# A change to a kernel

A Trainium2 kernel in raw Bass. Each change is traced through the code before it is run; then its result is given, and at the end why.

## The inputs

From the reference program:

~~~python
D_MODEL = 1024
BATCH = 1
SEQ = 1024
DEPTH = 1
CHUNK = 64
HEAD_DIM = 64
NORM_EPS = 1e-6
SB_HEADS = 4
SB_BLOCK = 128
SWA_HEADS = 4
SWA_KV_HEADS = 2
SWA_GROUP = SWA_HEADS // SWA_KV_HEADS
SWA_WINDOW = 128
SWA_WINDOW_CHUNKS = SWA_WINDOW // CHUNK
GLA_HEADS = 4
GLA_DK = 64
GLA_DV = 128
GLA_GATE_RANK = 16
GLA_GATE_TAU = 16.0
SB_W = SB_HEADS * HEAD_DIM
SWA_QW = SWA_HEADS * HEAD_DIM
SWA_KVW = SWA_KV_HEADS * HEAD_DIM
GLA_KW = GLA_HEADS * GLA_DK
GLA_VW = GLA_HEADS * GLA_DV
MIX_W = SB_W + SWA_QW + GLA_VW
IN_SPLITS = (SB_W, SB_W, SB_W, SWA_QW, SWA_KVW, SWA_KVW, GLA_KW, GLA_KW, GLA_VW, GLA_VW, GLA_GATE_RANK)
IN_W = sum(IN_SPLITS)
PEER_HEADS = 8
PEER_KEYS = 128
PEER_EXPERTS = PEER_KEYS * PEER_KEYS
PEER_DQ = 256
PEER_TOPK = 16
PEER_TOKEN_BLOCK = 128
kernel_name = "hybrid_sb_swa_gla_peer_trunk"
F32 = jnp.float32
_drawn_inputs = setup_inputs
def setup_inputs(seed: int = 0) -> dict:
    key = jax.random.key(seed)
    ks = jax.random.split(key, 20)
    n = jax.random.normal
    L, D = DEPTH, D_MODEL
    return {
        "x": n(ks[0], (BATCH, SEQ, D), F32),
        "c": n(ks[1], (BATCH, D), F32),
        "w_ada": n(ks[2], (L, D, 6 * D), F32) * (0.3 * D ** -0.5),
        "b_ada": n(ks[3], (L, 6 * D), F32) * 0.01,
        "g_norm_mix": 1.0 + 0.02 * n(ks[4], (L, D), F32),
        "w_in": n(ks[5], (L, D, IN_W), F32) * D ** -0.5,
        "g_q": 1.0 + 0.02 * n(ks[6], (L, HEAD_DIM), F32),
        "g_k": 1.0 + 0.02 * n(ks[7], (L, HEAD_DIM), F32),
        "sinks": 0.5 * n(ks[8], (L, SWA_HEADS), F32),
        "w_gla_a": n(ks[9], (L, GLA_GATE_RANK, GLA_KW), F32) * GLA_GATE_RANK ** -0.5,
        "b_gla_a": 0.01 * n(ks[10], (L, GLA_KW), F32),
        "g_mix_out": 1.0 + 0.02 * n(ks[11], (L, MIX_W), F32),
        "w_out": n(ks[12], (L, MIX_W, D), F32) * MIX_W ** -0.5,
        "g_norm_ffn": 1.0 + 0.02 * n(ks[13], (L, D), F32),
        "w_peer_q": n(ks[14], (L, D, PEER_HEADS * PEER_DQ), F32) * D ** -0.5,
        "peer_keys": n(ks[15], (L, 2, PEER_KEYS, PEER_DQ // 2), F32) * (PEER_DQ // 2) ** -0.5,
        "peer_u": n(ks[16], (L, PEER_EXPERTS, D), F32) * D ** -0.5,
        "peer_v": n(ks[17], (L, PEER_EXPERTS, D), F32),
    }
def setup_inputs(seed=0):
    import zlib
    import numpy as np
    out = dict(_drawn_inputs(seed))
    spreads = {}
    factors = {'b_ada': 3.414,
     'g_norm_mix': 6.988,
     'g_q': 8.0,
     'g_k': 8.0,
     'sinks': 8.0,
     'w_gla_a': 3.623,
     'b_gla_a': 64.0,
     'g_mix_out': 21.594,
     'g_norm_ffn': 26.198}
    for name, (base, spread) in spreads.items():
        noise = np.random.default_rng([zlib.crc32(name.encode()), seed]).standard_normal(out[name].shape)
        drawn = base * np.exp(spread * noise) if base else spread * noise
        out[name] = __import__('jax').numpy.asarray(drawn.astype(out[name].dtype))
    for name, factor in factors.items():
        out[name] = (out[name] * factor).astype(out[name].dtype)
    return out
~~~

## The kernel

This version passes the check below. Parts that the changes do not touch are left out, as marked.

~~~python
from contextlib import ExitStack
import numpy as np
import concourse.bass as bass
from concourse import mybir
F32 = mybir.dt.float32
F32R = mybir.dt.float32r
BF16 = mybir.dt.bfloat16
U32 = mybir.dt.uint32
ALU = mybir.AluOpType
ACT = mybir.ActivationFunctionType
AX = mybir.AxisListType
LINE = 512
P = 128
T = 1024
NT = T // P
D = 1024
KD = D // P
HALF = 512
EPS = 1e-6
HD = 64
H = 4
DV = 128
# ... lines 23 to 25 left out
TAU = 16.0
# ... lines 27 to 32 left out
TMW = 256
# ... lines 34 to 37 left out
NA = 4
NB_TILES = NT - NA
TA = NA * P
TBD = NB_TILES * P
# ... lines 42 to 44 left out
        self.eng, self.sem, self.n = eng, sem, 0
# ... lines 46 to 59 left out
def allocators(nc, ctx):
    def sb(name, shape, dt=F32):
        return ctx.enter_context(nc.sbuf_tensor(name, shape, dt, align_bytes=LINE if dt is F32R else 32))
    def ps(name, shape, dt=F32):
        return ctx.enter_context(nc.psum_tensor(name, shape, dt))
# ... lines 65 to 68 left out
class Norm:
    def __init__(self, nc, ctx, k, src, which, hi, lo, tag):
        sb, ps, sem = allocators(nc, ctx)
        self.nc, self.k, self.src, self.which, self.hi, self.lo = nc, k, src, which, hi, lo
# ... lines 73 to 80 left out
        self.turned = ps(tag + "turned", [P, 2, KD, P])
# ... lines 82 to 86 left out
    def columns(self, parts, n):
        per = NT // len(parts)
        return parts[n // per][:, :, n % per * P:(n % per + 1) * P]
    def load(self, sp, n):
        if n >= 4:
            sp.wait_ge(self.normed, n - 3)
        sp.dma_start(self.x[:, n % 4], self.src[n * P:(n + 1) * P, :]).then_inc(self.x_in[n % 4], 16)
    def deviation(self, act, n):
# ... lines 95 to 100 left out
        self.nc.scalar.activation(self.std[:, n:n + 1], self.ssq[:, n:n + 1], ACT.Sqrt, bias=self.eps[:, 0:1],
                                  scale=1.0 / D).then_inc(self.std_ready, 1)
    def split_high(self, act, n):
        act.wait_ge(self.full_ready, n + 1)
        self.nc.scalar.activation(self.columns(self.hi, n), self.full[:, n % 2], ACT.Copy).then_inc(self.hi_ready, 1)
# ... lines 106 to 125 left out
    def split_low(self, pool, n):
        pool.wait_ge(self.hi_ready, n + 1)
        self.nc.gpsimd.tensor_tensor(self.columns(self.lo, n), self.full[:, n % 2],
                                     self.columns(self.hi, n).bitcast(F32), ALU.subtract).then_inc(self.lo_ready, 1)
# ... lines 130 to 154 left out
def adaln_and_norm(nc, k, d, constants, hi, lo):
    with ExitStack() as ctx:
        sb, ps, sem = allocators(nc, ctx)
        norm = Norm(nc, ctx, k, d["x"], 0, (hi,), (lo,), "n1_")
        HJ = KD // 2
        BUF = 4
# ... lines 161 to 169 left out
        w_in = [sem(f"ada_w_in{b}") for b in range(BUF)]
        const_in, c_in, small_in, c_sig_ready, c_ready, row_ready, row_taken, vec = map(sem, (
# ... lines 172 to 253 left out
def project_in(nc, k, d, hi, lo, fm, tm, wide_row):
    with ExitStack() as ctx:
        sb, ps, sem = allocators(nc, ctx)
        raw = sb("w_in_raw", [P, 2, KD * TMW])
        whi = sb("w_in_hi", [P, 2, KD * TMW], F32R)
        wlo = sb("w_in_lo", [P, KD * TMW], F32R)
# ... lines 260 to 278 left out
        ada_used, row_ready, row_taken, vec, act_vec = map(sem, (
# ... lines 280 to 287 left out
        PAIRS = NTM // 2
# ... lines 289 to 325 left out
        with nc.Block(no_gpsimd_drain=True) as block:
# ... lines 327 to 352 left out
            def _(act):
# ... lines 354 to 357 left out
                def exponentials(g):
# ... lines 359 to 362 left out
                    nc.scalar.activation(decay[:, g].rearrange("p (t n) -> p t n", t=NT), ends, ACT.Exp,
                                         scale=1.0 / TAU).then_inc(e_ready, 1)
# ... lines 365 to 542 left out
def stick_breaking(nc, k, d, fm, tm, o, w_out, clear):
    HQ = NT // 2
    PAIRS = H // 2
    units = [(pair, half, j) for pair in range(PAIRS) for half in (1, 0) for j in range(HQ * half + HQ - 1, -1, -1)]
# ... lines 547 to 564 left out
    with ExitStack() as ctx:
        sb, ps, sem = allocators(nc, ctx)
# ... lines 567 to 583 left out
        with nc.Block(no_gpsimd_drain=True) as block:
# ... lines 585 to 720 left out
            def _(pool):
# ... lines 722 to 726 left out
                def scale(m, part):
# ... lines 728 to 767 left out
            def _(act):
# ... lines 769 to 778 left out
                for u in range(len(units)):
# ... lines 780 to 786 left out
                    if u == SQRT_AT:
                        act.wait_ge(eps_ready, 1)
                        act.wait_ge(summed, NT)
                        nc.scalar.activation(std[:, :, H:2 * H], ssq[:, :, H:2 * H], ACT.Sqrt, bias=eps[:, 0:1],
                                             scale=1.0 / HD)
                        nc.scalar.activation(std[:, :, 2 * H:], ssq[:, :, 2 * H:], ACT.Sqrt, bias=eps[:, 0:1],
                                             scale=1.0 / DV).then_inc(rooted, 1)
                        load_exp_and_ln(nc)
                act.wait_ge(head_summed, 2 * H - 1)
                nc.scalar.activation(std[:, :, 0:H], ssq[:, :, 0:H], ACT.Sqrt, bias=eps[:, 0:1],
                                     scale=1.0 / HD).then_inc(head_rooted, 1)
def sliding_window(nc, k, d, tm, o):
    W2 = 2 * P
    with ExitStack() as ctx:
        sb, ps, sem = allocators(nc, ctx)
# ... lines 802 to 814 left out
        raw = ps("sw_raw", [P, H, W2])
        turned = ps("sw_turned", [P, 2 * H, P])
# ... lines 817 to 941 left out
def gated_linear(nc, k, d, fm, tm, decays, o, clear):
    with ExitStack() as ctx:
        sb, ps, sem = allocators(nc, ctx)
# ... lines 945 to 961 left out
        gl_in, kend_ready, kt_ready, k_ready, upd_ready, state_ready, score_ready, att_ready, out_ready, out_taken, \
            zeroed, square_ready, ssq_ready, std_ready, rstd_ready, qk_steps = map(sem, (
# ... lines 964 to 968 left out
        with nc.Block() as block:
# ... lines 970 to 989 left out
            def _(pe):
# ... lines 991 to 1004 left out
                def scores(m):
# ... lines 1006 to 1012 left out
                    mm.then_inc(score_ready, 1)
# ... lines 1014 to 1042 left out
            def _(act):
                for g in range(2):
                    act.wait_ge(kt_ready, g + 1)
                    nc.scalar.activation(kend[:, :, g * P:(g + 1) * P], big[:, g].rearrange("p (t c) -> p t c", t=NT),
                                         ACT.Copy).then_inc(k_ready, 1)
                act.wait_ge(ssq_ready, NT)
                nc.scalar.activation(ssq[:], ssq[:], ACT.Sqrt, bias=eps[:, 0:1], scale=1.0 / HD).then_inc(std_ready, 1)
                for m in range(NT):
                    act.wait_ge(out_ready, m + 1)
                    nc.scalar.activation(o[:, m, 512:T].rearrange("p (g r c) -> p r g c", g=2, r=2), out, ACT.Copy).then_inc(out_taken, 1)
            @block.vector
            def _(dve):
# ... lines 1055 to 1079 left out
                for m in range(NT):
# ... lines 1081 to 1086 left out
                    dve.wait_ge(score_ready, m + 1)
# ... lines 1088 to 1091 left out
def split_in_place(nc, ctx, name, shape, side="left"):
    start = -(-nc.sbuf_base // LINE) * LINE
    raw = ctx.enter_context(nc.sbuf_tensor(name, shape, F32, side=side, align_bytes=LINE))
    low = nc.alloc_sbuf_tensor_at(name + "_low", shape, F32R, offset=nc.sbuf_top if side == "right" else start)
    return raw, low
# ... lines 1097 to 1100 left out
        sb, _, sem = allocators(nc, ctx)
# ... lines 1102 to 1113 left out
class OutWeights:
    def __init__(self, d, first, arrived):
        self.d, self.first, self.arrived = d, first, arrived
# ... lines 1117 to 1123 stand in the diff
        PIECES = 4
        KQ = KD // PIECES
        hi = sb("po_hi", [P, 2, KD, P], F32R)
# ... lines 1127 to 1139 stand in the diff
            = map(sem, ("po_turned_ready", "po_hi_ready", "po_lo_ready", "po_whi_ready", "po_wlo_ready", "po_y_ready",
                        "po_gated_ready", "po_x1_ready", "po_stored", "n2_ssq_ready", "n2_std_ready", "n2_rstd_ready",
                        "n2_normed", "n2_turned_ready", "n2_full_ready", "n2_hi_ready", "n2_lo_ready", "n2_eps_ready"))
        units = [(s, 2 * p + b) for p in range(NT // 2) for s in range(2) for b in range(2)]
        ends = [units.index((1, t)) for t in range(NT)]
        def rows(a, t):
            return a[t * P:(t + 1) * P, :]
        def columns(parts, t):
            return parts[t // NA][:, :, t % NA * P:(t % NA + 1) * P]
        def slot(t):
            return x[:, t % SLOTS]
        def blocks(t):
            return x[:, t % SLOTS].rearrange("p (k c) -> p k c", k=KD)
        with nc.Block(no_gpsimd_drain=True) as block:
            @block.sync
            def _(sp):
                w_out.load(sp, 1, raw[1])
                for t in range(NT):
# ... lines 1158 to 1164 stand in the diff
                    pool.wait_ge(x1_ready, ends[t] + 1)
                    pool.dma_start(rows(x1, t), o[:, t]).then_inc(stored, 16)
                def split_low(t):
                    pool.wait_ge(hi2_ready, t + 1)
# ... lines 1169 to 1178 stand in the diff
                def split_w(s, q):
# ... lines 1180 to 1186 stand in the diff
                        act.wait_ge(y_ready, ends[t - 2] + 1)
                    nc.scalar.activation(hi[:, t % 2], turned[:, t % 2], ACT.Copy).then_inc(hi_ready, 1)
                def deviation(t):
                    act.wait_ge(x1_ready, ends[t] + 1)
                    nc.scalar.activation(slot(t), o[:, t], ACT.Square, accum_out=ssq[:, t:t + 1]).then_inc(ssq_ready, 1)
                    act.wait_ge(ssq_ready, t + 1)
                    nc.scalar.activation(std[:, t:t + 1], ssq[:, t:t + 1], ACT.Sqrt, bias=eps[:, 0:1],
                                         scale=1.0 / D).then_inc(std_ready, 1)
                def modulated_high(t):
                    act.wait_ge(full_ready, t + 1)
                    nc.scalar.activation(columns(his, t), blocks(t), ACT.Copy).then_inc(hi2_ready, 1)
                split_w(0, 0)
                split_high(0)
                for q in range(1, PIECES):
                    split_w(0, q)
                split_high(1)
                for q in range(PIECES):
                    split_w(1, q)
                act.wait_ge(eps_ready, 1)
                for p in range(0, NT, 2):
# ... lines 1207 to 1212 stand in the diff
                        deviation(t)
                modulated_high(NT - 2)
                modulated_high(NT - 1)
            @block.vector
            def _(dve):
# ... lines 1218 to 1224 stand in the diff
                    if t >= 2:
                        dve.wait_ge(y_ready, ends[t - 2] + 1)
                    nc.vector.tensor_tensor(lo[:, t % 2], turned[:, t % 2], hi[:, t % 2].bitcast(F32),
                                            ALU.subtract).then_inc(lo_ready, 1)
                def residual(n):
                    s, t = units[n]
                    at = slice(s * HALF, (s + 1) * HALF)
                    dve.wait_ge(y_ready, n + 1)
                    nc.vector.tensor_tensor(o[:, t, at], y[:, n % 2], k.gate1[:, at], ALU.mult).then_inc(gated_ready, 1)
                    dve.wait_ge(gated_ready, n + 1)
                    dve.wait_ge(x_in[t % SLOTS], 16 * (t // SLOTS + 1))
                    nc.vector.tensor_tensor(o[:, t, at], o[:, t, at], x[:, t % SLOTS, at], ALU.add).then_inc(x1_ready, 1)
                def normalise(t):
                    dve.wait_ge(std_ready, t + 1)
                    nc.vector.reciprocal(rstd[:, t:t + 1], std[:, t:t + 1]).then_inc(rstd_ready, 1)
                    dve.wait_ge(rstd_ready, t + 1)
                    nc.vector.tensor_scalar(slot(t), o[:, t], rstd[:, t:t + 1], None, ALU.mult).then_inc(normed, 1)
# ... lines 1242 to 1248 stand in the diff
                split_w(0, 0)
                split_low(0)
                for q in range(1, PIECES):
                    split_w(0, q)
                split_low(1)
                for q in range(PIECES):
                    split_w(1, q)
                for p in range(0, NT, 2):
# ... lines 1257 to 1260 left out
                    for b in range(2):
                        residual(2 * p + 2 + b)
                        if p + b + 2 < NT:
                            split_low(p + b + 2)
# ... lines 1265 to 1270 stand in the diff
                    if t >= 2:
                        pe.wait_ge(lo_ready, t - 1)
                    for j in range(KD):
                        mm = nc.tensor.transpose(turned[:, t % 2, j], o[:, t, j * P:(j + 1) * P], k.ident[:])
# ... lines 1275 to 1284 stand in the diff
                for n, (s, t) in enumerate(units):
                    if s == 0:
                        pe.wait_ge(lo_ready, t + 1)
                    if n >= 2:
                        pe.wait_ge(gated_ready, n - 1)
# ... lines 1290 to 1296 stand in the diff
                    mm.then_inc(y_ready, 1)
                    if s == 0:
                        if t + 2 < NT:
                            turn(t + 2)
# ... lines 1301 to 1307 stand in the diff
    def __init__(self, nc, ctx, d, hi, lo, acts, tag, inputs):
        sb, ps, sem = allocators(nc, ctx)
        self.nc, self.src, self.hi, self.lo, self.acts = nc, d["peer_u"], hi, lo, acts
        self.u, self.uhi, self.ulo = inputs.u, inputs.uhi, inputs.ulo
        self.out = sb(tag + "act", [P, 2, TA])
        self.ps = ps(tag + "dots", [P, 2, TA])
# ... lines 1314 to 1317 left out
    def load(self, sp, n, c):
        src = self.src[n] if isinstance(n, int) else self.src[bass.ds(n, 1)].rearrange("a p k i -> (a p) k i")
        sp.dma_start(self.u[:, c], src).then_inc(self.u_in[c], 16)
    def load_first(self, sp):
        self.load(sp, 0, 0)
        self.load(sp, 1, 1)
    def load_and_store(self, sp, n, c, more):
        if more:
            sp.wait_ge(self.ulo_ready, n + 1)
            self.load(sp, n + 2, c)
# ... lines 1328 to 1333 left out
    def split_high(self, act, n, c, turn, first):
        act.wait_ge(self.u_in[c], 16 * turn + 16)
        if not first:
            act.wait_ge(self.dots_ready, n - 1)
        self.nc.scalar.activation(self.uhi[:, c], self.u[:, c], ACT.Copy).then_inc(self.uhi_ready, 1)
    def split_low(self, dve, n, c, first):
        dve.wait_ge(self.uhi_ready, n + 1)
        if not first:
            dve.wait_ge(self.dots_ready, n - 1)
        for kk in (slice(0, KD // 2), slice(KD // 2, KD)):
            last = self.nc.vector.scalar_tensor_tensor(self.ulo[:, c, kk], self.uhi[:, c, kk].bitcast(F32), -1.0,
                                                       self.u[:, c, kk], ALU.mult, ALU.add)
        last.then_inc(self.ulo_ready, 1)
# ... lines 1347 to 1350 left out
        for kk in range(KD):
# ... lines 1352 to 1355 left out
        for kk in range(KD):
# ... lines 1357 to 1359 left out
    def gelu(self, act, n, c, turn, first):
# ... lines 1361 to 1363 left out
        self.nc.scalar.activation(self.out[:, c], self.ps[:, c], ACT.Gelu).then_inc(self.gelu_ready, 1)
class ExpertInputs:
    def __init__(self, nc, ctx, d):
        sem = allocators(nc, ctx)[2]
        def sb(name, shape, dt=F32):
            return ctx.enter_context(nc.sbuf_tensor(name, shape, dt, side="right", align_bytes=LINE if dt is F32R else 32))
# ... lines 1370 to 1385 left out
    def high_u(self, act, c, turn):
        act.wait_ge(self.u_in[c], 16 * turn + 16)
        self.nc.scalar.activation(self.uhi[:, c], self.u[:, c], ACT.Copy).then_inc(self.uhi_ready, 1)
    def low_u(self, dve, n, c):
        dve.wait_ge(self.uhi_ready, n + 1)
        for kk in (slice(0, KD // 2), slice(KD // 2, KD)):
# ... lines 1392 to 1397 left out
class RouteInputs:
    def __init__(self, nc, ctx, d):
# ... lines 1400 to 1410 stand in the diff
    WIDE = ROWS * TOPK
    CAND = WIDE + (TOPK - ROWS) * SHORT
    assert all((a + 1) * (b + 1) > TOPK for a in range(ROWS, TOPK) for b in range(SHORT, TOPK))
    LOWEST = -3.0e38
# ... lines 1415 to 1420 stand in the diff
        dense_gate = sb("ro_dense_gate", [P, NB_TILES, P])
# ... lines 1422 to 1429 stand in the diff
        top = sb("ro_top", [P, 2, NT, TOPK])
        top_at = sb("ro_top_at", [P, 2, NT, TOPK], U32)
# ... lines 1432 to 1440 left out
        pick = sb("ro_pick", [P, NT, TOPK, TOPK], BF16)
        equal = sb("ro_equal", [P, PH * TOPK * TOPK])
# ... lines 1443 to 1452 stand in the diff
        gate_placed = [sem(f"ro_gate_placed{t}") for t in range(NB_TILES)]
        stream.stores = [(a, 16 * KEYS // 2) for a in ahead.stored]
        TAIL = range(PH * PER_HEAD, KEYS)
        with nc.Block(no_gpsimd_drain=True) as block:
            @block.sync
            def _(sp):
# ... lines 1459 to 1462 left out
                sp.wait_ge(lo_ready, 2)
                sp.dma_start(raw[:], d["w_peer_q"][1]).then_inc(w_in, 16)
                chunks(0)
                with sp.Fori(1, PH - 1) as h:
                    sp.wait_ge(lo_ready, 2 * h + 2)
                    sp.dma_start(raw[:], d["w_peer_q"][bass.ds(h + 1, 1)].rearrange("a p b k c -> (a p) b k c")).then_inc(w_in, 16)
# ... lines 1469 to 1479 left out
            def _(pool):
                elements = scratch[:].rearrange("a i t -> (a i t)").unsqueeze(1)
                places = dense_place[:].rearrange("p q t -> p (q t)")
                def split(h, p):
                    pool.wait_ge(hi_ready, 2 * h + p + 1)
                    nc.gpsimd.tensor_tensor(wlo[:, p], raw[:, p], whi[:, p].bitcast(F32),
                                            ALU.subtract).then_inc(lo_ready, 1)
                def place_gates(h):
# ... lines 1488 to 1491 left out
                    for q in range(TOPK * h, TOPK * h + TOPK):
                        for t in range(NB_TILES):
                            i = q * NB_TILES + t
                            nc.gpsimd.indirect_dma_start(
# ... lines 1496 to 1503 stand in the diff
                            split(h + 1, p)
                    if h:
# ... lines 1506 to 1508 left out
                    pool.wait_ge(gate_placed[t], 16 * P)
            @block.tensor
# ... lines 1511 to 1528 stand in the diff
                    pe.wait_ge(qT_ready, 2 * h + p + 1)
                    if not first or p:
                        pe.wait_ge(score_ready, 2 * h + p)
                    for t in range(NT):
                        mm = nc.tensor.matmul(s_ps[:, t], qT[:, p, t * P:(t + 1) * P], keys[:, p],
                                              start=True, stop=True)
                    mm.then_inc(s_ready, 1)
# ... lines 1536 to 1538 left out
                def head(h, first):
                    queries(h, 0, first)
                    if not first:
                        dots(h, 0, first)
                    queries(h, 1, first)
# ... lines 1544 to 1555 left out
            def _(act):
                def split(h, p):
                    act.wait_ge(w_in, 16 * h + 16)
                    nc.scalar.activation(whi[:, p], raw[:, p], ACT.Copy).then_inc(hi_ready, 1)
                def head(h, first, last):
                    def queries(p):
# ... lines 1562 to 1568 stand in the diff
                            act.wait_ge(score_used, h)
                        nc.scalar.activation(score[:, p], s_ps[:], ACT.Copy).then_inc(score_ready, 1)
                    def chunks(pair):
                        for c in range(2):
                            n, turn = PER_HEAD * h + 2 * pair + c, PER_HEAD // 2 * h + pair
                            ahead.gelu(act, n, c, turn, first and pair == 0)
                            ahead.split_high(act, n + 2, c, turn + 1, False)
                    for p in range(2):
                        queries(p)
                        if not last:
                            split(h + 1, p)
# ... lines 1580 to 1585 left out
                    scores(1)
                    for pair in range(0 if first else 2, PER_HEAD // 2):
                        chunks(pair)
# ... lines 1589 to 1596 stand in the diff
                with act.Fori(1, PH - 1) as h:
                    head(h, False, False)
                head(PH - 1, False, True)
                for n in TAIL:
                    ahead.gelu(act, n, n % 2, n // 2, False)
                    if n + 2 < KEYS:
                        ahead.split_high(act, n + 2, n % 2, n // 2 + 1, False)
# ... lines 1604 to 1608 left out
            def _(dve):
                def gates(h, link, low_half):
                    dve.wait_ge(exp_ready, h + 1)
# ... lines 1612 to 1614 left out
                    nc.vector.scalar_tensor_tensor(dense_expert[:, :, at], second_key[:, NA:, at], float(KEYS),
                                                   first_key[:, NA:, at], ALU.mult, ALU.add)
# ... lines 1617 to 1621 left out
                    if h == 0:
                        nc.vector.tensor_copy(dense_gate[:, :, at], gate[:, NA:, at]).then_inc(dense_ready, 1)
# ... lines 1624 to 1634 left out
                    nc.vector.tensor_tensor(dense_gate[:, :, at], gate[:, NA:, at], before[:], ALU.add).then_inc(dense_ready, 1)
                def head(h, first, final=False):
# ... lines 1637 to 1661 left out
                    dve.wait_ge(score_ready, 2 * h + 2)
# ... lines 1663 to 1665 left out
                    nc.vector.tensor_copy(top_key[:], top_at[:]).then_inc(score_used, 1)
# ... lines 1667 to 1679 left out
                    nc.vector.tensor_tensor(shifted[:], best[:], best[:, :, 0:1].to_broadcast([P, NT, TOPK]),
                                            ALU.subtract).then_inc(shifted_ready, 1)
# ... lines 1682 to 1697 left out
                def link(ins):
                    links[0] += 1
                    ins.then_inc(vec, 1)
                    dve.wait_ge(vec, links[0])
                    dve.nop(nofuse=True)
                dve.wait_ge(const_in, 32)
# ... lines 1704 to 1727 left out
def experts(nc, k, d, hi, lo, total, scratch, acts, sparse, x1, result, stream):
# ... lines 1729 to 1735 left out
    with ExitStack() as ctx:
        sb, ps, sem = allocators(nc, ctx)
# ... lines 1738 to 1741 left out
        whi = sb("ex_whi", [P, 2, 2, TBD], F32R)
        wlo = sb("ex_wlo", [P, 2, 2, TBD], F32R)
# ... lines 1744 to 1755 left out
        vhi_ready, vlo_ready, dots_ready, gelu_ready, weighted, whi_ready, wlo_ready, \
            y_ready, y_added, held_ready, pick_weighted, row_added, prod_ready = map(sem, (
# ... lines 1758 to 1763 left out
        which = sparse.row[:].rearrange("p q t -> p (q t)")
# ... lines 1765 to 1772 left out
        with nc.Block(no_gpsimd_drain=True) as block:
# ... lines 1774 to 1871 left out
            def _(act):
# ... lines 1873 to 1875 left out
                def multiply(s, b, j, first):
# ... lines 1877 to 1881 left out
                    nc.scalar.activation(prod[:, h], ring[:, i, h * HALF:(h + 1) * HALF], ACT.Copy,
                                         scale=present[:, b, i:i + 1]).then_inc(prod_ready, 1)
                stream.high_u(act, 1, 0)
                stream.stores_done(act)
                def stage(s, b, first, last):
# ... lines 1887 to 1891 left out
                    for c in range(2):
# ... lines 1893 to 1906 left out
                        nc.scalar.activation(whi[:, b, c], dots[:, c], ACT.Copy).then_inc(whi_ready, 1)
# ... lines 1908 to 1912 left out
            def _(dve):
# ... lines 1914 to 1918 left out
                def add(s, n, first):
                    dst = total[:, NA + (HELD + n) // 2, n % 2 * HALF:(n % 2 + 1) * HALF]
                    dve.wait_ge(y_ready, ADDED * s + n + 1)
# ... lines 1922 to 1934 left out
                def low_weights(s, b, c):
                    dve.wait_ge(whi_ready, 2 * s + c + 1)
                    low_part(wlo[:, b, c], whi[:, b, c], dots[:, c]).then_inc(wlo_ready, 1)
# ... lines 1938 to 1941 left out
                def add_row(s, j, first):
# ... lines 1943 to 1947 left out
                    else:
                        dve.wait_ge(row_added, 2 * PER * s + j - 2 * NA + 1)
                        nc.vector.tensor_tensor(total[:, t, at], total[:, t, at], prod[:, h], ALU.add).then_inc(row_added, 1)
                stream.low_u(dve, 1, 1)
                def stage(s, b, first, last):
# ... lines 1953 to 1962 left out
                    for c in range(2):
                        n = 2 * s + c
                        if not first:
                            dve.wait_ge(y_ready, ADDED * s - ADDED)
# ... lines 1967 to 2014 left out
class Sparse:
    def __init__(self, nc, ctx):
        def sb(name, shape, dt=F32):
            return ctx.enter_context(nc.sbuf_tensor(name, shape, dt, side="right"))
# ... lines 2019 to 2022 left out
def trunk(nc, d, out):
    TAKEN.clear()
    x1 = nc.dram_tensor("x1_scratch", [T, D], F32)
    gates = nc.dram_tensor("gate_scratch", [KEYS, P, TBD], F32)
    acts = nc.dram_tensor("act_scratch", [KEYS, P, TA], F32)
    with ExitStack() as ctx:
        sb, ps, sem = allocators(nc, ctx)
        k = Kept()
        k.ident = sb("ident", [P, P])
        k.shift, k.scale = sb("shift", [P, 2, KD]), sb("scale", [P, 2, KD])
        k.gate2 = sb("gate2", [P, D])
        with ExitStack() as mix:
            def sbm(name, shape, dt=F32):
                return mix.enter_context(nc.sbuf_tensor(name, shape, dt, side="right"))
# ... lines 2037 to 2039 left out
            names = ("ident", "neg_tri", "neg_ones", "sb_far", "sb_near")
            with ExitStack() as parts:
                sbp = allocators(nc, parts)[0]
                k.neg_tri, k.neg_ones, k.sb_far, k.sb_near = (sbp(n, [P, P]) for n in names[1:])
                constants = tuple(zip((k.ident, k.neg_tri, k.neg_ones, k.sb_far, k.sb_near), names))
                with ExitStack() as normed:
                    hi, lo = (normed.enter_context(nc.sbuf_tensor(n, [P, KD, T], F32R, side="right", align_bytes=LINE))
                              for n in ("h_hi", "h_lo"))
                    adaln_and_norm(nc, k, d, constants, hi, lo)
                    fm = sbp("fm", [P, NFM, T])
                    tm = sbp("tm", [P, NT, NTM * TMW])
                    wide_row = sbp("wide_row", [P, T])
                    project_in(nc, k, d, hi, lo, fm, tm, wide_row)
# ... lines 2053 to 2056 left out
                w_out = OutWeights(d, split_in_place(nc, mix, "w_out_first", [P, KD, HALF], "right"), [sem(f"w_out_arrived{s}") for s in range(2)])
                sliding_window(nc, k, d, tm, o)
                stick_breaking(nc, k, d, fm, tm, o, w_out, clear)
            hi_b, lo_b = sb("h2_hi_b", [P, KD, TBD], F32R), sb("h2_lo_b", [P, KD, TBD], F32R)
            picks = ctx.enter_context(ExitStack())
            sbp = allocators(nc, picks)[0]
# ... lines 2063 to 2069 stand in the diff
        route(nc, k, d, (hi_a, hi_b), (lo_a, lo_b), sparse, acts, gates, first, stream)
        routing.close()
        picks.close()
        total = sb("total", [P, NT, D])
        experts(nc, k, d, hi_b, lo_b, total, gates, acts, sparse, x1, out, stream)
def _layout(inputs):
    def rep(a, shape):
        return np.ascontiguousarray(np.broadcast_to(a, shape))
    def col(a):
        return np.ascontiguousarray(np.asarray(a).reshape(-1, P).T)
    x = {n: np.asarray(a) for n, a in inputs.items()}
    order = np.array(SWA_ORDER)
    w_in = x["w_in"][0]
    cuts = np.cumsum([0, 256, 256, 256, 256, 128, 128, 256, 256, 512, 512, RANK])
    sb_q, sb_k, sb_v, sw_q, sw_k, sw_v, gl_q, gl_k, gl_v, gl_g, gl_r = (
        w_in[:, a:b] for a, b in zip(cuts[:-1], cuts[1:]))
    sw_q = sw_q.reshape(D, H, HD)[:, order].reshape(D, H * HD)
    def blocks(w, wide):
        return np.ascontiguousarray(w.reshape(KD, P, -1, wide).transpose(2, 1, 0, 3).reshape(-1, P, KD * wide))
# ... lines 2089 to 2096 left out
    return {
        "x": x["x"][0], "w_ada": x["w_ada"][0], "w_out": x["w_out"][0],
# ... lines 2099 to 2102 left out
        "w_in_fm": blocks(np.concatenate([sb_q, sb_k, gl_q, gl_k], 1), P),
        "w_in_lr": blocks(gl_r, RANK)[0],
# ... lines 2105 to 2133 left out
~~~

## The check

Each version is built for the chip and then run in the instruction-level simulator with its race detector on. The run must end, and the outputs must be finite and agree with the reference within bounds. A version can fail by a data race, a semaphore race, a deadlock, NaN or inf, wrong values, a read of memory that it has not written, or a refusal by the build. The simulator fills memory that was never written with NaN and refuses most reads of bytes that still belong to an earlier tile.

## Change 1, to the kernel above

~~~diff
--- before.py
+++ after.py
@@ -1117,7 +1117,7 @@
     def load(self, sp, half, dst):
         sp.dma_start(dst[:], self.d["w_out"][:, half * HALF:(half + 1) * HALF]
                      .rearrange("(k p) n -> p k n", p=P)).then_inc(self.arrived[half], 16)
-def project_out_and_norm(nc, k, d, o, w_out, x1, his, los, load_ahead):
+def project_out_and_norm(nc, k, d, o, w_out, x1, his, los, queries):
     with ExitStack() as ctx:
         sb, ps, sem = allocators(nc, ctx)
         SLOTS = 3
@@ -1127,13 +1127,15 @@
         lo = sb("po_lo", [P, 2, KD, P], F32R)
         second, second_low = split_in_place(nc, ctx, "po_w_second", [P, KD, HALF])
         raw, wlo = (w_out.first[0], second), (w_out.first[1], second_low)
-        whi = sb("po_whi", [P, 2, KD, HALF], F32R)
+        whi = (queries.as_out_weights(), sb("po_whi", [P, KD, HALF], F32R))
         x = sb("po_x", [P, SLOTS, D])
         ssq, std, rstd = (sb("po_" + n, [P, NT]) for n in ("ssq", "std", "rstd"))
         eps = sb("po_eps", [P, 1])
         turned = ps("po_turned", [P, 2, KD, P])
         y = ps("po_y", [P, 2, HALF])
         turned2 = ps("po_turned2", [P, KD, P])
+        q_ps = turned[:].rearrange("p b k c -> p b (k c)")
+        normed_banks = [turned2[:]] * (NT - 1) + [y[:].rearrange("p s (k c) -> p (s k) c", c=P)]
         x_in = [sem(f"po_x_in{b}") for b in range(SLOTS)]
         turned_ready, hi_ready, lo_ready, whi_ready, wlo_ready, y_ready, gated_ready, x1_ready, stored, \
             ssq_ready, std_ready, rstd_ready, normed, turned2_ready, full_ready, hi2_ready, lo2_ready, eps_ready \
@@ -1158,7 +1160,7 @@
                     if t >= SLOTS:
                         sp.wait_ge(lo2_ready, t - SLOTS + 1)
                     sp.dma_start(slot(t), rows(d["x"], t)).then_inc(x_in[t % SLOTS], 16)
-                load_ahead(sp)
+                queries.load(sp)
             @block.gpsimd
             def _(pool):
                 def store(t):
@@ -1169,10 +1171,15 @@
                     nc.gpsimd.tensor_tensor(columns(los, t), blocks(t), columns(his, t).bitcast(F32),
                                             ALU.subtract).then_inc(lo2_ready, 1)
                 for p in range(0, NT, 2):
+                    if p == NT - 2:
+                        for i in range(2):
+                            queries.split_low(pool, i)
                     store(p)
                     store(p + 1)
                     split_low(p)
-                    split_low(p + 1)
+                    if p < NT - 2:
+                        split_low(p + 1)
+                pool.wait_ge(lo2_ready, NT - 1)
                 pool.wait_ge(stored, 16 * NT)
             @block.scalar
             def _(act):
@@ -1180,7 +1187,7 @@
                     if q == 0:
                         act.wait_ge(w_out.arrived[s], 16)
                     at = slice(q * KQ, (q + 1) * KQ)
-                    nc.scalar.activation(whi[:, s, at], raw[s][:, at], ACT.Copy).then_inc(whi_ready, 1)
+                    nc.scalar.activation(whi[s][:, at], raw[s][:, at], ACT.Copy).then_inc(whi_ready, 1)
                 def split_high(t):
                     act.wait_ge(turned_ready, t + 1)
                     if t >= 2:
@@ -1207,6 +1214,11 @@
                     if p:
                         modulated_high(p - 2)
                         modulated_high(p - 1)
+                    if p == NT - 2:
+                        act.wait_ge(y_ready, units.index((0, NT - 1)) + 1)
+                        act.wait_ge(queries.w_in, 16)
+                        for i in range(2):
+                            queries.split_high(act, i)
                     for t in (p, p + 1):
                         if t + 2 < NT:
                             split_high(t + 2)
@@ -1218,7 +1230,7 @@
                 def split_w(s, q):
                     dve.wait_ge(whi_ready, PIECES * s + q + 1)
                     at = slice(q * KQ, (q + 1) * KQ)
-                    nc.vector.tensor_tensor(wlo[s][:, at], raw[s][:, at], whi[:, s, at].bitcast(F32),
+                    nc.vector.tensor_tensor(wlo[s][:, at], raw[s][:, at], whi[s][:, at].bitcast(F32),
                                             ALU.subtract).then_inc(wlo_ready, 1)
                 def split_low(t):
                     dve.wait_ge(hi_ready, t + 1)
@@ -1242,7 +1254,7 @@
                 def modulate(t):
                     dve.wait_ge(turned2_ready, t + 1)
                     for j in range(KD):
-                        last = nc.vector.tensor_scalar(blocks(t)[:, j], turned2[:, j], k.scale[:, 1, j:j + 1],
+                        last = nc.vector.tensor_scalar(blocks(t)[:, j], normed_banks[t][:, j], k.scale[:, 1, j:j + 1],
                                                        k.shift[:, 1, j:j + 1], ALU.mult, ALU.add)
                     last.then_inc(full_ready, 1)
                 nc.vector.memset(eps[:], EPS).then_inc(eps_ready, 1)
@@ -1265,6 +1277,9 @@
                         normalise(p + b)
                 modulate(NT - 2)
                 modulate(NT - 1)
+                dve.wait_ge(hi2_ready, NT)
+                nc.vector.tensor_tensor(columns(los, NT - 1), blocks(NT - 1), columns(his, NT - 1).bitcast(F32),
+                                        ALU.subtract).then_inc(lo2_ready, 1)
             @block.tensor
             def _(pe):
                 def turn(t):
@@ -1275,10 +1290,12 @@
                     mm.then_inc(turned_ready, 1)
                 def turn_normed(t):
                     pe.wait_ge(normed, t + 1)
-                    if t:
+                    if t == NT - 1:
+                        pe.wait_ge(gated_ready, 2 * NT)
+                    elif t:
                         pe.wait_ge(full_ready, t)
                     for j in range(KD):
-                        mm = nc.tensor.transpose(turned2[:, j], slot(t)[:, j * P:(j + 1) * P], k.ident[:])
+                        mm = nc.tensor.transpose(normed_banks[t][:, j], slot(t)[:, j * P:(j + 1) * P], k.ident[:])
                     mm.then_inc(turned2_ready, 1)
                 turn(0)
                 turn(1)
@@ -1290,7 +1307,7 @@
                     for kk in range(KD):
                         if t == 0 and kk % KQ == 0:
                             pe.wait_ge(wlo_ready, PIECES * s + kk // KQ + 1)
-                        for a, b in ((hi, whi[:, s]), (hi, wlo[s]), (lo, whi[:, s])):
+                        for a, b in ((hi, whi[s]), (hi, wlo[s]), (lo, whi[s])):
                             mm = nc.tensor.matmul(y[:, n % 2], a[:, t % 2, kk], b[:, kk],
                                                   start=kk == 0 and a is hi and b is not wlo[s],
                                                   stop=kk == KD - 1 and a is lo)
@@ -1301,7 +1318,13 @@
                         if t >= 2:
                             turn_normed(t - 2)
                 turn_normed(NT - 2)
+                pe.wait_ge(lo_ready, NT)
+                pe.wait_ge(lo2_ready, NA)
+                queries.high_products(pe, q_ps, 0, 0, (his[0], los[0]))
                 turn_normed(NT - 1)
+                queries.high_products(pe, q_ps, 1, 0, (his[0], los[0]))
+                for i in range(2):
+                    queries.low_products(pe, q_ps, i, 0, his[0])
 PER_HEAD = 12
 LEAD = 4
 class Ahead:
@@ -1400,11 +1423,35 @@
         sb, ps, sem = allocators(nc, ctx)
         self.d = d
         self.raw, self.keys, self.iota = sb("ro_raw", [P, 2, KD, P]), sb("ro_keys", [P, 2, KEYS]), sb("ro_iota", [P, TOPK])
-        self.w_in, self.const_in = nc.alloc_semaphore("ro_w_in"), nc.alloc_semaphore("ro_const_in")
+        self.split = sb("ro_w_split", [P, 2, 2, KD, P], F32R)
+        self.whi, self.wlo = self.split[:, 0], self.split[:, 1]
+        self.w_in, self.const_in, self.hi_ready, self.lo_ready = (
+            nc.alloc_semaphore(n) for n in ("ro_w_in", "ro_const_in", "ro_hi_ready", "ro_lo_ready"))
+        self.nc = nc
     def load(self, sp):
         sp.dma_start(self.raw[:], self.d["w_peer_q"][0]).then_inc(self.w_in, 16)
         sp.dma_start(self.keys[:], self.d["peer_keys_T"]).then_inc(self.const_in, 16)
         sp.dma_start(self.iota[:], self.d["iota_rep"][:, 0:TOPK]).then_inc(self.const_in, 16)
+    def as_out_weights(self):
+        return self.split[:].rearrange("p a b k c -> p (a b k c)").rearrange("p (k n) -> p k n", k=KD)
+    def split_high(self, act, p):
+        self.nc.scalar.activation(self.whi[:, p], self.raw[:, p], ACT.Copy).then_inc(self.hi_ready, 1)
+    def split_low(self, pool, p):
+        pool.wait_ge(self.hi_ready, p + 1)
+        self.nc.gpsimd.tensor_tensor(self.wlo[:, p], self.raw[:, p], self.whi[:, p].bitcast(F32),
+                                     ALU.subtract).then_inc(self.lo_ready, 1)
+    def high_products(self, pe, q_ps, p, s, b):
+        pe.wait_ge(self.hi_ready, p + 1)
+        for kk in range(KD):
+            for a in b:
+                self.nc.tensor.matmul(q_ps[:, p, s * HALF:(s + 1) * HALF], self.whi[:, p, kk], a[:, kk],
+                                      start=kk == 0 and a is b[0], stop=False)
+    def low_products(self, pe, q_ps, p, s, b):
+        pe.wait_ge(self.lo_ready, p + 1)
+        for kk in range(KD):
+            mm = self.nc.tensor.matmul(q_ps[:, p, s * HALF:(s + 1) * HALF], self.wlo[:, p, kk], b[:, kk],
+                                       start=False, stop=kk == KD - 1)
+        return mm
 def route(nc, k, d, hi, lo, sparse, acts, scratch, inputs, stream):
     ROWS = 3
     SHORT = 4
@@ -1415,6 +1462,7 @@
     with ExitStack() as ctx:
         sb, ps, sem = allocators(nc, ctx)
         first_key, second_key, gate = (sb(n, [P, NT, P]) for n in ("first_key", "second_key", "pick_gate"))
+        q_ps = ps("ro_q_ps", [P, 2, T])
         ahead = Ahead(nc, ctx, d, hi[0], lo[0], acts, "ra_", stream)
         expert = sb("ro_expert", [P, NA, P])
         dense_expert = sb("ro_dense_expert", [P, NB_TILES, P])
@@ -1422,8 +1470,7 @@
         before = sb("ro_before", [P, NB_TILES, TOPK])
         dense_place = sb("ro_dense_place", [P, P, NB_TILES], U32)
         raw, keys, iota, w_in, const_in = inputs.raw, inputs.keys, inputs.iota, inputs.w_in, inputs.const_in
-        whi = sb("ro_whi", [P, 2, KD, P], F32R)
-        wlo = sb("ro_wlo", [P, 2, KD, P], F32R)
+        whi, wlo, hi_ready, lo_ready = inputs.whi, inputs.wlo, inputs.hi_ready, inputs.lo_ready
         qT = sb("ro_qT", [P, 2, T])
         score = sb("ro_score", [P, 2, NT, KEYS])
         rest = sb("ro_rest", [P, NT, KEYS])
@@ -1443,10 +1490,9 @@
         shifted = sb("ro_shifted", [P, NT, TOPK])
         total = sb("ro_total", [P, NT])
         inverse = sb("ro_inverse", [P, NT])
-        q_ps = ps("ro_q_ps", [P, T])
         s_ps = ps("ro_s_ps", [P, NT, KEYS])
-        hi_ready, lo_ready, q_ready, qT_ready, s_ready, score_ready, score_used, shifted_ready, \
-            exp_ready, vec = map(sem, ("ro_hi_ready", "ro_lo_ready", "ro_q_ready", "ro_qT_ready",
+        q_ready, qT_ready, s_ready, score_ready, score_used, shifted_ready, \
+            exp_ready, vec = map(sem, ("ro_q_ready", "ro_qT_ready",
                                        "ro_s_ready", "ro_score_ready", "ro_score_used", "ro_shifted_ready",
                                        "ro_exp_ready", "ro_vec"))
         token_ready, expert_ready, dense_ready = map(sem, ("ro_token_ready", "ro_expert_ready", "ro_dense_ready"))
@@ -1496,8 +1542,6 @@
                                 elements, bass.IndirectOffsetOnAxis(ap=places[:, i:i + 1], axis=0),
                                 dense_gate[:, t, q:q + 1], None).then_inc(gate_placed[t], 16)
                 nc.gpsimd.iota(sparse.token[:], [[P, NA]], 0, 1, True).then_inc(token_ready, 1)
-                for p in range(2):
-                    split(0, p)
                 for h in range(PH):
                     if h + 1 < PH:
                         for p in range(2):
@@ -1511,18 +1555,21 @@
             def _(pe):
                 pe.wait_ge(const_in, 32)
                 def queries(h, p, first):
+                    if first:
+                        inputs.high_products(pe, q_ps, p, 1, (hi[1], lo[1]))
+                        inputs.low_products(pe, q_ps, p, 1, hi[1]).then_inc(q_ready, 1)
+                        return
                     pe.wait_ge(hi_ready, 2 * h + p + 1)
-                    if not first or p:
-                        pe.wait_ge(qT_ready, 2 * h + p)
+                    pe.wait_ge(qT_ready, 2 * h + p - 1)
                     for s in range(2):
                         for kk in range(KD):
                             for b in (hi, lo):
-                                nc.tensor.matmul(q_ps[:, s * HALF:(s + 1) * HALF], whi[:, p, kk], b[s][:, kk],
+                                nc.tensor.matmul(q_ps[:, p, s * HALF:(s + 1) * HALF], whi[:, p, kk], b[s][:, kk],
                                                  start=kk == 0 and b is hi, stop=False)
                     pe.wait_ge(lo_ready, 2 * h + p + 1)
                     for s in range(2):
                         for kk in range(KD):
-                            mm = nc.tensor.matmul(q_ps[:, s * HALF:(s + 1) * HALF], wlo[:, p, kk], hi[s][:, kk],
+                            mm = nc.tensor.matmul(q_ps[:, p, s * HALF:(s + 1) * HALF], wlo[:, p, kk], hi[s][:, kk],
                                                   start=False, stop=kk == KD - 1)
                     mm.then_inc(q_ready, 1)
                 def scores(h, p, first):
@@ -1562,7 +1609,7 @@
                         act.wait_ge(q_ready, 2 * h + p + 1)
                         if not first:
                             act.wait_ge(s_ready, 2 * h + p - 1)
-                        nc.scalar.activation(qT[:, p], q_ps[:], ACT.Copy).then_inc(qT_ready, 1)
+                        nc.scalar.activation(qT[:, p], q_ps[:, p], ACT.Copy).then_inc(qT_ready, 1)
                     def scores(p):
                         act.wait_ge(s_ready, 2 * h + p + 1)
                         if not first:
@@ -1589,8 +1636,6 @@
                 def exponents(h):
                     act.wait_ge(shifted_ready, h + 1)
                     nc.scalar.activation(shifted[:], shifted[:], ACT.Exp).then_inc(exp_ready, 1)
-                for p in range(2):
-                    split(0, p)
                 for c in range(2):
                     ahead.split_high(act, c, c, 0, True)
                 head(0, True, False)
@@ -2063,7 +2108,7 @@
             hi_a, lo_a = sbp("h2_hi_a", [P, KD, TA], F32R), sbp("h2_lo_a", [P, KD, TA], F32R)
             routing = picks.enter_context(ExitStack())
             first = RouteInputs(nc, routing, d)
-            project_out_and_norm(nc, k, d, o, w_out, x1, (hi_a, hi_b), (lo_a, lo_b), first.load)
+            project_out_and_norm(nc, k, d, o, w_out, x1, (hi_a, hi_b), (lo_a, lo_b), first)
         recycle(nc)
         sparse = Sparse(nc, ctx)
         stream = ExpertInputs(nc, ctx, d)
~~~

### Trace

1. The hunks in order.
- `load_ahead` becomes `queries`, a `RouteInputs`.
- `whi` becomes a pair: `queries.as_out_weights()` for half 0 and `po_whi` `[P, KD, HALF]` for half 1. `q_ps` is a view of `turned`. `normed_banks[7]` is a view of `y`.
- SP calls `queries.load`.
- Pool does two query splits before `store(6)`, drops `split_low(7)`, and waits `lo2_ready >= 7`.
- ACT: new indexing of `whi`, and two query high splits at p = 6.
- DVE: new indexing, `modulate` reads `normed_banks[t]`, and a new last subtract increments `lo2_ready`.
- PE: `turn_normed(7)` waits on `gated_ready` and writes `y`; query products for s = 0 go into `turned`.
- `RouteInputs` gains `ro_w_split`, two semaphores and helpers.
- `route`: `q_ps` becomes `[P, 2, T]` and is allocated first; whi, wlo and their semaphores come from `inputs`; the head 0 splits go; head 0 multiplies only s = 1; later waits on `qT_ready` drop by one; ACT copies `q_ps[:, p]`.
- `trunk` passes `first`.

2. Shapes. `ro_w_split` has 2·2·8·128 = 4096 elements, 16 KiB. Viewed as `(k n)` with k = 8, n is 512 = HALF, so it fits `whi[0]`. In the projection, `po_whi` shrinks by 16 KiB and the split adds 16 KiB. In `route`, `ro_whi` and `ro_wlo` (8 KiB each) go. Net growth is alignment only, after `iota` (64 bytes). A total cannot be formed.

3. Is `whi[0]` overwritten too early? `units` for p = 3 is (0,6),(0,7),(1,6),(1,7) at 12 to 15. ACT waits `y_ready >= 14`, so unit 13 is complete, the last with s = 0. Matmuls complete in program order (the Trainium skill, "TensorE: Matmul & The Clock Gate"). DVE's reads of `whi[0]` in `split_w` came before `wlo_ready`, which PE awaited. Pool writes `wlo`, the second half of the same bytes, only after `self.hi_ready >= p + 1`. Closed.

4. Can ACT hang on `queries.w_in`? SP reaches `queries.load` after x load 7, which waits `lo2_ready >= 5`. That is Pool's `split_low(4)`, needing `hi2_ready >= 5`, which ACT gives in `modulated_high(4)` just before the new wait. Pool meets its new query splits only at p = 6, after `split_low(5)`. Unit 13 needs `gated_ready >= 12` and `lo_ready >= 8`; the latter comes from `split_high(7)` in ACT's p = 4 trip. Lines 1257 to 1260 of DVE are left out, but ACT's wait adds nothing new: `modulated_high(5)` needs `turn_normed(5)`, which PE issues after unit 13. No cycle shows.

5. Is `turned` free for query products? PE waits `lo_ready >= 8`. The eighth `split_low` on DVE itself waited `hi_ready >= 8`, so both readers are done. `pe.wait_ge(lo2_ready, NA)` = 4 covers tokens 0 to 3, that is `his[0]`, `los[0]`. `turned` is 8 KiB, four banks; p = 0, s = 0 is the first bank and p = 1, s = 0 the third. Each group starts with `start` on its first matmul only. The Trainium skill ("PSUM — Partial Sum Buffer") says the clear covers the bank of the output, so the two groups, and s = 1 later in banks two and four, do not disturb each other.

6. Does `y` hold `turn_normed(7)` safely? `gated_ready >= 16` means `residual(15)` has read `y`. `modulate(7)` waits `turned2_ready >= 8` before reading it. `modulate(6)` may still read `turned2`, but PE now writes other banks. The view `[P, 8, 128]` over two banks matches. Closed.

7. Do partial sums survive into `route`? The projection allocates 4 + 2 + 2 banks with `turned` first; `route` allocates `q_ps` (4) before `Ahead` (2) and `s_ps` (2). Both start where the outer scope ends, since the printed `trunk` takes no PSUM outside. Head 0 adds s = 1 products and then copies `q_ps[:, p]`, whose s = 0 half ended with `low_products` in the projection. The body of `recycle` is left out; the query semaphores come from `nc.alloc_semaphore` as `ro_w_in` does.

8. Counts in `route`. `hi_ready` and `lo_ready` arrive at 2. SP's `wait_ge(lo_ready, 2)` holds and `raw` is free. ACT's `split(1, p)` follows `q_ready >= p + 1`, so `whi[:, p]` is no longer read. For h = 1, p = 0, PE waits `qT_ready >= 1`, the copy of head 0, p = 0, which is the prior reader of `q_ps[:, 0]`. For h = 7, p = 1 it waits 14, the copy of h = 6, p = 1. Both right.

9. The new split of `lo2_ready` between engines. Pool issues `split_low` for tokens 0 to 6: seven increments. DVE does token 7:
`dve.wait_ge(hi2_ready, NT)` then `...then_inc(lo2_ready, 1)`. Its data inputs are ordered: `blocks(7)` by its own `modulate` through `full_ready`, `his` by ACT. Which increments can meet each wait? SP waits at most 5 and PE waits 4. PE's wait of 4 precedes `turn_normed(7)`, which precedes `modulate(7)`, `modulated_high(7)` and DVE's increment. SP's wait of 5 precedes x load 7, which `residual` for token 7 needs. Those two close.

10. Pool's own wait is `pool.wait_ge(lo2_ready, NT - 1)` = 7. Is Pool's seventh increment ordered before DVE's? Pool's `split_low(6)` waits `hi2_ready >= 7` and then runs. DVE needs only `hi2_ready >= 8`, and ACT issues `modulated_high(7)` right after `modulated_high(6)` with a wait on `full_ready` alone. `full_ready` 8 comes from `modulate(7)`, which needs `turned2_ready` 8, which needs `normed`, `gated_ready` and the earlier `lo2_ready >= 4`. None of these waits for Pool's token 6. PE's later `low_products` wait on the query `lo_ready`, which Pool increments before `split_low(6)`.

11. So with Pool at 6 increments and its token 6 subtract running, DVE's increment can bring `lo2_ready` to 7. Pool's wait then passes with its own write to `los[1]` unfinished. In the other order, Pool's seventh meets it. Could Pool's queue order save this? A wait is handled by the sequencer, and the skill's PSUM page says the sequencer waits for dispatch, not completion. Could the left-out DVE lines order it? They lie in the loop, before `modulate(6)`, whereas Pool's token 6 needs `hi2_ready` 7, which comes after `modulate(6)`. They cannot. Two engines' unordered increments can each satisfy one wait.

12. Does this reach data? The block has `no_gpsimd_drain=True`, and `route`'s first `high_products` reads `lo[1]` after `hi_ready` alone, which is already met. The barrier at the block's end is not printed, so a stale read of `los[1]` is possible but not certain. The ambiguous wait is met first, in the projection block.

13. Weighing. Overwriting `whi[0]`, the carried PSUM sums and the `y` reuse all close. The fault left is Pool's wait for 7 on `lo2_ready`, which either Pool's seventh increment or DVE's single one can satisfy, with nothing ordering them on any schedule. The forecast is a semaphore race; a pass remains possible if the detector tolerates the pair of increments.

Verdict before the run: it fails with a semaphore race (chance of passing: 23 in 100).

### Result

The version failed with a semaphore race.

~~~text
SemaphoreRace: DVE (I-4714) increments semaphore 229:n2_lo_ready from 7 to 8 and is not ordered after Pool (I-4400)'s wait for it >= 7, which can be met by Pool (I-4388) (incremented it to 6), Pool (I-4398) (incremented it to 7) and also by Pool (I-4388) (incremented it to 6) and this update: on hardware the wait may pass after either.
~~~

## Why change 1 failed

Another version passed the same check. Against the failing version:

~~~diff
--- before.py
+++ after.py
@@ -1131,10 +1131,10 @@
         x = sb("po_x", [P, SLOTS, D])
         ssq, std, rstd = (sb("po_" + n, [P, NT]) for n in ("ssq", "std", "rstd"))
         eps = sb("po_eps", [P, 1])
-        turned = ps("po_turned", [P, 2, KD, P])
+        q_ps = queries.q_ps
+        turned = q_ps[:].rearrange("p b (k c) -> p b k c", c=P)
         y = ps("po_y", [P, 2, HALF])
         turned2 = ps("po_turned2", [P, KD, P])
-        q_ps = turned[:].rearrange("p b k c -> p b (k c)")
         normed_banks = [turned2[:]] * (NT - 1) + [y[:].rearrange("p s (k c) -> p (s k) c", c=P)]
         x_in = [sem(f"po_x_in{b}") for b in range(SLOTS)]
         turned_ready, hi_ready, lo_ready, whi_ready, wlo_ready, y_ready, gated_ready, x1_ready, stored, \
@@ -1279,7 +1279,7 @@
                 modulate(NT - 1)
                 dve.wait_ge(hi2_ready, NT)
                 nc.vector.tensor_tensor(columns(los, NT - 1), blocks(NT - 1), columns(his, NT - 1).bitcast(F32),
-                                        ALU.subtract).then_inc(lo2_ready, 1)
+                                        ALU.subtract)
             @block.tensor
             def _(pe):
                 def turn(t):
@@ -1427,7 +1427,7 @@
         self.whi, self.wlo = self.split[:, 0], self.split[:, 1]
         self.w_in, self.const_in, self.hi_ready, self.lo_ready = (
             nc.alloc_semaphore(n) for n in ("ro_w_in", "ro_const_in", "ro_hi_ready", "ro_lo_ready"))
-        self.nc = nc
+        self.nc, self.q_ps = nc, ps("ro_q_ps", [P, 2, T])
     def load(self, sp):
         sp.dma_start(self.raw[:], self.d["w_peer_q"][0]).then_inc(self.w_in, 16)
         sp.dma_start(self.keys[:], self.d["peer_keys_T"]).then_inc(self.const_in, 16)
@@ -1462,7 +1462,7 @@
     with ExitStack() as ctx:
         sb, ps, sem = allocators(nc, ctx)
         first_key, second_key, gate = (sb(n, [P, NT, P]) for n in ("first_key", "second_key", "pick_gate"))
-        q_ps = ps("ro_q_ps", [P, 2, T])
+        q_ps = inputs.q_ps
         ahead = Ahead(nc, ctx, d, hi[0], lo[0], acts, "ra_", stream)
         expert = sb("ro_expert", [P, NA, P])
         dense_expert = sb("ro_dense_expert", [P, NB_TILES, P])
~~~

The last DVE subtract ends in `ALU.subtract).then_inc(lo2_ready, 1)`, on the semaphore that Pool's `split_low` increments seven times (tokens 0 to 6). Pool then runs `pool.wait_ge(lo2_ready, NT - 1)`, a wait for 7.

DVE waits `hi2_ready >= 8`. That chain runs through `modulated_high(7)`, `modulate(7)` and `turn_normed(7)`, and nothing in it waits for Pool's token 6 subtract. With Pool at 6, either Pool's seventh increment (I-4398) or DVE's (I-4714) brings 7, and the wait (I-4400) passes. The deciding rule, that such a wait must not be meetable by another engine's unordered increment, comes from the message.

The repair drops DVE's `.then_inc(lo2_ready, 1)`. Only Pool's seven increments remain, so 7 means that all seven subtracts completed. This cures the ambiguity. DVE's subtract then has no semaphore and relies on the block's end, whose code is not printed.

On a chip the wait could pass while token 6 of `los[1]` is still being written. The earlier `stored` DMAs do not cover that subtract. Whether `route` then reads stale bytes depends on the unprinted block end under `no_gpsimd_drain=True` and on `recycle`, whose body is not printed either; not run.

The trace in hindsight. Steps 9 to 11 decided it and match the message: Pool at 6, then either engine's increment.

Step 12 is false in "after `hi_ready` alone": `pe.wait_ge(const_in, 32)` also stands before it. That wait does not order Pool's subtract either.

Step 13 says the carried PSUM sums "close", but step 7 showed only matching offsets (4 + 2 + 2 banks). It did not test that `po_turned` writes the s = 0 half and `ro_q_ps` reads it under another allocation. The run stopped earlier, so that doubt stays open.

Steps 4 and 11 touched left-out DVE lines and argued around them. Step 7 passed over the unseen `recycle`, step 12 the unseen block end.

To carry over. When a change moves one iteration's work to another engine but keeps its increment on the shared semaphore, recount every wait on it. Check that no threshold can be reached by the new engine's increment while the old engine's last one is outstanding.
